# A change to a kernel

A Trainium2 kernel in raw Bass. Each change is traced through the code before it is run; then its result is given, and at the end why.

## The inputs

From the reference program:

~~~python
D_MODEL = 2048
BATCH = 1
SEQ = 128
DEPTH = 1
DEC_BATCH = 1
DEC_SEQ = 256
PAST_LEN = 128
GRID_W = 64
HEAD_DIM = 64
MIX_W = D_MODEL
A_W = 3 * MIX_W // 8
B_W = MIX_W // 4
C_W = MIX_W - A_W - B_W
HA = A_W // HEAD_DIM
HC = C_W // HEAD_DIM
WIN_R = 8
WIN_C = 16
QBLK_C = WIN_C
KBLK_C = 2 * WIN_C
CONV_K = 31
W_RANK = 64
A_RANK = 64
G_RANK = 128
D_FF = 11 * D_MODEL // 4
N_MOD = 6
Q_BLOCK = 128
SPLIT_SIZES = (A_W, A_W, A_W, B_W, B_W, C_W, C_W, C_W, W_RANK, W_RANK, A_RANK, A_RANK, G_RANK)
IN_COLS = 3 * A_W + 2 * B_W + 3 * C_W + 2 * W_RANK + 2 * A_RANK + G_RANK
ATTN_SCALE = HEAD_DIM ** -0.5
DECAY_SCALE = 0.606531
RMS_EPS = 1e-6
LN_EPS = 1e-5
GN_EPS = 64e-5
L2_EPS = 1e-12
MASK_VALUE = -1e30
kernel_name = 'hybrid_diffusion_natten_conformer_rwkv7_step'
~~~

The reference program's inputs, by name, type and shape:

~~~text
x_prompt: float32 [1, 128, 2048]
x_sample: float32 [1, 256, 2048]
cache_k: float32 [1, 1, 128, 12, 64]
cache_v: float32 [1, 1, 128, 12, 64]
state_fwd: float32 [1, 1, 12, 64, 64]
state_bwd: float32 [1, 1, 12, 64, 64]
c: float32 [1, 2048]
c_ctx: float32 [2048]
norm1_g: float32 [1, 2048]
norm2_g: float32 [1, 2048]
w_mod: float32 [1, 2048, 12288]
b_mod: float32 [1, 12288]
w_in: float32 [1, 2048, 6016]
w_out: float32 [1, 2048, 2048]
rpb: float32 [1, 12, 15, 31]
conv_w: float32 [1, 31, 512]
conv_b: float32 [1, 512]
conv_ln_g: float32 [1, 512]
conv_ln_b: float32 [1, 512]
rwkv_w0: float32 [1, 2, 768]
rwkv_w_lora: float32 [1, 2, 64, 768]
rwkv_a0: float32 [1, 2, 768]
rwkv_a_lora: float32 [1, 2, 64, 768]
rwkv_g_lora: float32 [1, 128, 768]
rwkv_k_k: float32 [1, 768]
rwkv_k_a: float32 [1, 768]
rwkv_r_k: float32 [1, 12, 64]
rwkv_ln_g: float32 [1, 768]
rwkv_ln_b: float32 [1, 768]
w_up: float32 [1, 2048, 11264]
ffn_conv_w: float32 [1, 3, 5632]
ffn_conv_b: float32 [1, 5632]
w_down: float32 [1, 5632, 2048]
final_g: float32 [2048]
~~~

## The kernel

This version passes the check below. Parts that the changes do not touch are left out, as marked.

~~~python
from contextlib import ExitStack
import concourse.bass as bass
from concourse import mybir
ALU = mybir.AluOpType
ACT = mybir.ActivationFunctionType
F32 = mybir.dt.float32
F32R = mybir.dt.float32r
AX = mybir.AxisListType
P = 128
D = 2048
KT = D // P
TOK = 3 * P
HD = 64
# ... lines 14 to 31 left out
SCALE = HD ** -0.5
# ... lines 33 to 48 left out
IN_BLOCKS = ([("chan", "q", 256 * j, 256, 2 * j) for j in range(3)]
# ... lines 50 to 53 left out
             + [("chan", "lora", 5632, 256, 0), ("chan", "lora", 5888, 128, 2)]
# ... lines 55 to 109 left out
    return SPLIT[k] if k < N_SPLIT else k - N_SPLIT + P_OUT
FRONT = MOD_END[3] + SPLITS
H_AT = {MOD_END[1] + SPLITS - 1: (0, 1, 2, 3)}
H_AT.update((MOD_END[3] + k, (4 + 2 * k, 5 + 2 * k)) for k in range(2))
LAG_TAKE = SPLITS + 3
BANKS = 6
ITEMS = []
for _acc in ACCS:
    _kind, _what, _c, _w, _j = IN_BLOCKS[_acc[0]]
    _what = "parked" if _acc[1] else _what
    for _s in range(3 if _kind == "tok" else _w // P):
        _eng = "act" if _what in ("parked", "v", "rkv", "glu_b", "lora") else "dve"
        ITEMS.append((_acc, _kind, _what, _j, _s, _eng))
ATT = [(t, h) for t in range(3) for h in range(HA)]
NP = len(ATT) // 2
GROUPS = 3
UNITS = [(0, 0, 0, True), (0, 1, 0, False), (1, 0, 0, True), (2, 1, 0, True), (2, 0, 2, False), (1, 1, 2, False)]
NG = len(UNITS)
NU = GROUPS * NG
FINAL = {1: (0, 0, (0, 1)), 4: (1, 2, (3, 4)), 5: (2, 1, (2, 5))}
# ... lines 130 to 141 stand in the diff
ORDER_POOL = ["F0", "kk", "k0", "TTp", "bon", "Bb", "dP"]
def steps(order, u):
    picked = []
    for step in order:
        v = u + SHIFT.get(step, 1)
        if not 0 <= v < NU:
            continue
        if (step in ("kk", "kkb") and v % NG) or (step in ("k0", "k0b") and (v % NG < NG - 1 or v + 1 == NU)) or (step in ("out", "in") and v % NG != 2) or (step[0] == "F" and v % NG not in FINAL):
            continue
        picked.append((step, v))
    return picked
PERIODS = range(-1, NU + 2)
def unit(v):
    return (v % 2, v // NG, *UNITS[v % NG])
def bank_of(m):
    return 2 + m % BANKS
def evacs(eng, m):
    return sum(1 for it in ITEMS[:m] if it[5] == eng)
def build(nc, a, out):
    ctx = ExitStack()
    with ctx:
# ... lines 163 to 209 left out
        ps_t = ctx.enter_context(nc.psum_tensor("ps", [P, 8 * 512], F32))
        ps = ps_t[:, :].rearrange("p (b n) -> p b n", b=8)
# ... lines 212 to 237 left out
        lora, o = carve(arena, o, 3, TOK)
# ... lines 239 to 256 left out
        par[0], o = carve(wmix, o, 12, HW)
        sraw, o = carve(wmix, o, HW)
        S, o = carve(wmix, o, 2 * 5, CT, HD)
        bonus, o = carve(wmix, o, 2 * NG, HH)
        st6, o = carve(wmix, o, 4, HH)
        kss, o = carve(wmix, o, 3, HH)
        O_MIX = o
        assert o <= 2 * SPLITS * PART, o
        Nm, XT, TTm, ZA, ZU, QT, zrT, bkT, MT, Sh, dP = ([None, None] for _ in range(11))
        ends = []
        for z, region in enumerate((ring, arena)):
            Nm[z], o = carve(region, 2 * PIECE if z == 0 else 0, HH, CHUNK)
            XT[z], o = carve(region, o, 2, 2, P)
            TTm[z], o = carve(region, o, HH, CHUNK)
            ZA[z], o = carve(region, o, HH, 2, HD)
            ZU[z], o = carve(region, o, HH, 2, HD)
            QT[z], o = carve(region, o, 2, CT, CHUNK)
            zrT[z], o = carve(region, o, CT, 2, P)
            bkT[z], o = carve(region, o, 2, CT, P)
            MT[z], o = carve(region, o, 2, CT, HD)
            Sh[z], o = carve(region, o, 2, CT, HD)
            dP[z], o = carve(region, o, 2, CT, HD)
            ends.append(o)
        Am = [None] * 3
        assert ends[0] <= RING * PIECE
        Am[0], ends[0] = carve(ring, 0, HH, 4, CHUNK)
        Am[1], o = carve(arena, ends[1], HH, 4, CHUNK)
        Am[2], o = carve(arena, o, HH, 4, CHUNK)
        par[1], o = carve(arena, o, 12, HW)
        assert o <= O_RKV, (o, O_RKV)
        late = [(ubuf, HW * i) for i in range(2400 // HW)]
        late += [(arena, o + HW * i) for i in range((O_RKV - o) // HW)]
        early_out = [(wmix, HW * i) for i in range(2 * PART // HW)]
        early_out += [(ring, ends[0] + HW * i) for i in range((2 * PIECE - ends[0]) // HW)]
        k2 = late.pop(8)
        Oacc = [carve(*late.pop(0), HW)[0] for t in range(3)]
        sq = [carve(*late.pop(0), HW)[0] for _ in range(2)]
        sout, _ = carve(*late.pop(0), HW)
        eN, b1 = ([carve(*late.pop(0), HW)[0] for z in range(2)] for _ in range(2))
        sqb, _ = carve(*early_out.pop(0), HW)
        kkn = [carve(*at, HW)[0] for at in (early_out.pop(6), early_out.pop(5), k2)]
        eE, eP, eT, kd, btil, ktil, tW, tA = ([carve(*early_out.pop(0), HW)[0] for z in range(2)] for _ in range(8))
# ... lines 299 to 334 left out
        s_vt, s_vc = sem("s_vt"), sem("s_vc")
        s_csig, s_expb = sem("s_csig"), sem("s_expb")
        s_mz = sem("s_mz")
        s_ssq, s_cvr, s_xn, s_xt, s_xc = sem("s_ssq"), sem("s_cvr"), sem("s_xn"), sem("s_xt"), sem("s_xc")
        s_mrow, s_mcT, s_mcol, s_h = sem("s_mrow"), sem("s_mcT"), sem("s_mcol"), sem("s_h")
        s_eact, s_edve = sem("s_eact"), sem("s_edve")
        s_d, s_a = sem("s_d"), sem("s_a")
        s_rpl, s_rdp = sem("s_rpl"), sem("s_rdp")
        s_var, s_root, s_cdiag, s_crow = sem("s_var"), sem("s_root"), sem("s_cdiag"), sem("s_crow")
        s_pad = sem("s_pad")
        s_cbuf, s_cmean, s_ccen, s_csq, s_cvar, s_cn, s_cy = (sem(n) for n in (
            "s_cbuf", "s_cmean", "s_ccen", "s_csq", "s_cvar", "s_cn", "s_cy"))
        s_E0, s_E1, s_Bmask = sem("s_E0"), sem("s_E1"), sem("s_Bmask")
        s_Bm, s_Bh = ([sem(f"{n}{i}") for i in range(3)] for n in ("s_Bm", "s_Bh"))
        s_cache, s_ckt, s_ckc, s_knt, s_knc, s_out = (sem(n) for n in (
            "s_cache", "s_ckt", "s_ckc", "s_knt", "s_knc", "s_out"))
        s_sc, s_sm, s_ex, s_nr, s_pt, s_ptc, s_pv, s_pvc = (sem(n) for n in (
            "s_sc", "s_sm", "s_ex", "s_nr", "s_pt", "s_ptc", "s_pv", "s_pvc"))
        s_rA, s_rAm = sem("s_rA"), sem("s_rAm")
        s_S0, s_sraw, s_sT = sem("s_S0"), sem("s_sraw"), sem("s_sT")
        s_par, s_parf = ([sem(f"{n}{b}") for b in range(2)] for n in ("s_par", "s_parf"))
        s_reW, s_rdP, s_rbon, s_rT0p, s_cc, s_rkd, s_rbp, s_rbq, s_rdQ = (sem(n) for n in (
            "s_reW", "s_rdP", "s_rbon", "s_rT0p", "s_cc", "s_rkd", "s_rbp", "s_rbq", "s_rdQ"))
        (s_rlora, s_rpre, s_rsig, s_rcum, s_rexp, s_rtil, s_rbar, s_rtr, s_rtc, s_rN, s_rNc, s_rT0,
         s_rAV, s_rAVc, s_rX, s_rXm, s_rTp, s_rTu, s_rZU, s_rZUc, s_rQM, s_rQMc, s_rSp, s_rS, s_rO, s_rdone,
         s_fg, s_fy, s_fT, s_fc, s_stT, s_stc, s_stout) = (sem(n) for n in (
             "s_rlora", "s_rpre", "s_rsig", "s_rcum", "s_rexp", "s_rtil", "s_rbar", "s_rtr", "s_rtc", "s_rN", "s_rNc", "s_rT0", "s_rAV", "s_rAVc", "s_rX", "s_rXm", "s_rTp", "s_rTu", "s_rZU",
             "s_rZUc", "s_rQM", "s_rQMc", "s_rSp", "s_rS", "s_rO", "s_rdone", "s_fg", "s_fy", "s_fT", "s_fc",
             "s_stT", "s_stc", "s_stout"))
        s_x2, s_gT, s_grow, s_G, s_gb, s_oc = (sem(n) for n in ("s_x2", "s_gT", "s_grow", "s_G", "s_gb", "s_oc"))
        s_ssq2, s_xn2, s_xtp, s_xts, s_h2 = sem("s_ssq2"), sem("s_xn2"), sem("s_xtp"), sem("s_xts"), sem("s_h2")
        s_gb2 = sem("s_gb2")
        s_uc, s_ucv, s_usg, s_uact = sem("s_uc"), sem("s_ucv"), sem("s_usg"), sem("s_uact")
        s_dc, s_fgl, s_fss, s_yf, s_kt = sem("s_dc"), sem("s_fgl"), sem("s_fss"), sem("s_yf"), sem("s_kt")
        s_fx, s_froot, s_ya = sem("s_fx"), sem("s_froot"), sem("s_ya")
        def toks(t):
            return slice(P * t, P * t + P)
        def half(p):
            return slice(64 * p, 64 * p + 64)
        def closing(gr):
            return min(gr, 1)
        def width(n):
            kind, i, _ = STREAM[n // 2] if n < P_OUT else ("", 0, 0)
            return half_kt(i) * IN_BLOCKS[i][3] if kind == "in" else PART
        def arrived(n):
            w = width(n)
            return ring[:, (n // 2 % RING) * PIECE + (n % 2) * w:(n // 2 % RING) * PIECE + (n % 2 + 1) * w]
        def used(eng, n):
            if n < P_DOWN:
                eng.wait_ge(s_blk, DONE.get(n, n + 1))
# ... lines 385 to 397 left out
        def _(sp):
# ... lines 399 to 422 left out
            def params(gr, rows=range(12)):
                cs = slice(HW * gr, HW * gr + HW)
# ... lines 425 to 429 left out
                for i in rows:
# ... lines 431 to 435 left out
                    ap = src[i].broadcast_to([P, HW]) if i < 7 or i in (9, 10) else src[i]
                    sp.dma_start(par[b][:, i, :], ap).then_inc(s_par[b] if i < 9 else s_parf[b], 16)
            def states(gr):
                for d in range(2):
                    src = a["state_fwd" if d == 0 else "state_bwd"][0, 0, HH * gr:HH * gr + HH]
                    sp.dma_start(sraw[half(d), :].rearrange("p (h k) -> p h k", h=HH),
# ... lines 442 to 454 left out
            for gr in range(GROUPS):
                sp.wait_ge(s_stc, gr + 1)
                for d in range(2):
                    dst = out["new_state_fwd" if d == 0 else "new_state_bwd"][0, 0, HH * gr:HH * gr + HH]
                    sp.dma_start(dst.rearrange("h v k -> v h k"),
                                 sout[half(d), :].rearrange("p (h k) -> p h k", h=HH)).then_inc(s_stout, 16)
# ... lines 461 to 463 left out
                if gr == 0:
                    sp.wait_ge(s_rbon, NG)
                    sp.wait_ge(s_rlora, NG)
                    sp.wait_ge(s_fy, 3)
                    sp.wait_ge(s_fg, 3)
                    for i in range(3):
                        if i:
                            sp.wait_ge(s_rlora, NG + 3 + i)
# ... lines 472 to 480 left out
            for done in (s_rtc, s_rpl, s_rbon, s_rdP):
# ... lines 482 to 515 left out
            for t in range(3):
                dst = out["y_prompt"][0] if t == 0 else out["y_sample"][0, P * (t - 1):P * t]
                for c, scaled in enumerate((s_ya, s_yf)):
                    sp.wait_ge(scaled, t + 1)
                    sp.dma_start(dst[:, DOWN_W * c:DOWN_W * (c + 1)], x3[:, t, DOWN_W * c:DOWN_W * (c + 1)]).then_inc(s_out, 16)
# ... lines 521 to 523 left out
        def _(pool):
# ... lines 525 to 578 left out
            idb = idc.unsqueeze(1).broadcast_to([P, HH, CHUNK])
# ... lines 580 to 587 left out
            def rwkv_step(u, step, v):
                z, gr, t, d, s0, first = unit(v)
# ... lines 590 to 593 left out
                elif step == "bon":
# ... lines 595 to 597 left out
                    pool_tt(sqb, rkv[:, t, HW * gr:HW * gr + HW], kd[z], ALU.mult).then_inc(s_rbq, 1)
                    pool.wait_ge(s_rbq, v + 1)
                    pool_tt(sqb, sqb, par[gr % 2][:, 6, :], ALU.mult).then_inc(s_rbp, 1)
                elif step == "dP":
                    pool.wait_ge(s_rexp, 2 * v + 2)
# ... lines 603 to 605 left out
                    for k in range(2):
                        if k:
                            pool.wait_ge(s_rdQ, v + 1)
                        for p in range(2):
                            hp = p ^ k
                            src = eT[z][half(p), :].rearrange("p (i a c) -> p i a c", i=CT, a=2)[:, :, hp, :]
                            last = pool_tt(dP[z][half(hp), p, :, :], src,
                                           consts[half(p), C_ID + 64 * p:C_ID + 64 * p + 64].unsqueeze(1).broadcast_to([HD, CT, HD]), ALU.mult)
                        last.then_inc((s_rdQ, s_rdP)[k], 1)
                    pool.wait_ge(s_rdP, v + 1)
                elif step == "F0":
                    root(st6[:, 3, :])
                elif step == "TTp":
                    if v >= 2:
                        pool.wait_ge(s_rZU, v - 1)
                    nc.gpsimd.tensor_copy(TTm[z], idb).then_inc(s_rT0p, 1)
                elif step == "Bb":
                    pool.wait_ge(s_rtil, 2 * v + 2)
                    pool.wait_ge(s_rexp, 2 * v + 2)
                    if v >= 2:
                        pool.wait_ge(s_rZU, v - 1)
                    nc.gpsimd.tensor_copy(ZA[z][:, :, 0, :], eE[z].rearrange("p (h c) -> p h c", h=HH))
# ... lines 628 to 640 left out
        def _(pe):
            mm, tr = nc.tensor.matmul, nc.tensor.transpose
            def three(o_, lh, ll, rh, rl, start, stop):
                mm(o_, lh, rh, start=start, stop=False)
                mm(o_, lh, rl, start=False, stop=False)
                return mm(o_, ll, rh, start=False, stop=stop)
# ... lines 647 to 653 left out
            for g, rows in enumerate((2 * KT, 128, 124, 100, 88)):
                tr(ps[:, g, 0:rows], vrow[0:rows, g, :], ident[0:rows, 0:rows]).then_inc(s_vt, 1)
            def turn_x(t):
                pe.wait_ge(s_xn, t + 1)
                for g in range(4):
# ... lines 659 to 662 left out
                    for j in range(4):
                        last = tr(ps[:, bank, toks(j)], xn[:, t, toks(4 * g + j)], ident)
                    last.then_inc(s_xt, 1)
            def mod_part(n, i, p):
# ... lines 667 to 671 left out
                for g in range(MG):
                    last = mm(ps[32 * g:32 * g + 2, i % 2, 0:BLK], c2_t[:, 2 * q:2 * q + 2], w_raw[:, g, :], start=(q == 0), stop=(q == KT - 1))
                last.then_inc(s_blk, 1)
            def mod_cols(i):
                pe.wait_ge(s_mrow, i + 1)
                for j in range(2):
                    last = mm(ps[:, i % 2, BLK + 2 * MG * j:BLK + 2 * MG * (j + 1)], modrow(i)[:, toks(j)],
                              ident.rearrange("p (g b) -> p g b", g=MG)[:, :, 0:2], start=True, stop=True)
                last.then_inc(s_mcT, 1)
            def in_part(n, j, p):
# ... lines 682 to 694 left out
                for s in range(tiles):
                    for k in range(kq):
                        q = kq * (2 * p + n % 2) + k
                        at = dict(start=(q == 0 or (parked and q == KP)), stop=(q == KT - 1 or (parked and q == KP - 1)))
# ... lines 699 to 728 left out
            for i, c0 in enumerate((2 * KT, 5 * KT)):
                last = tr(ps[0:2 * KT, 4, toks(i)], modcol[:, c0:c0 + KT, :].rearrange("p k g -> p (k g)"), ident)
            last.then_inc(s_gT, 1)
            def cached(b):
# ... lines 733 to 737 left out
                for i in range(3):
                    last = tr(ps[:, 5, toks(i)], ck[:, toks(3 * b + i)], ident)
                last.then_inc(s_ckt, 1)
            def conv_mean():
                pe.wait_ge(s_cbuf, 1)
                for t in range(BT):
                    last = mm(ps[:, 5, 0:CW], consts[:, C_MEAN:C_MEAN + P], cbuf[:, t, :], start=(t == 0), stop=(t == BT - 1))
                last.then_inc(s_cmean, 1)
                for i in range(6):
                    last = tr(ps[:, 2 + i // 3, toks(i % 3)], qkT[:, 6 + i, 0:P], ident)
                last.then_inc(s_knt, 1)
            def conv_var():
                pe.wait_ge(s_csq, 1)
                pe.wait_ge(s_ckc, 2)
                for t in range(BT):
                    last = mm(ps[0:1, 5, 0:CW], consts[:, C_MEAN:C_MEAN + 1], csq[:, t, :], start=(t == 0), stop=(t == BT - 1))
                last.then_inc(s_cvar, 1)
            def conv_cols():
                pe.wait_ge(s_cvr, 1)
                for i, at in enumerate((0, P + PADC, 2 * P + PADC)):
                    last = mm(ps[:, 5, i:i + 1], crow[0:1, at:at + P], consts[0:1, C_BONES:C_BONES + 1], start=True, stop=True)
                last.then_inc(s_cvar, 1)
            def conv_rows():
                pe.wait_ge(s_cdiag, 1)
                for t in range(3):
                    last = mm(ps[:, 5, toks(t)], consts[:, C_MEAN:C_MEAN + P], cdiag[:, t, :], start=True, stop=True)
                last.then_inc(s_crow, 1)
            def scores(m):
# ... lines 766 to 775 left out
                if t == 0:
                    for r, b in zip(rows, banks):
                        mm(ps[:, b, 0:P], qkT[r, i, toks(t)], qkT[r, 6 + i, 0:P], start=True, stop=True).then_inc(s_sc, 1)
                else:
                    for k, b in enumerate(banks):
                        mm(ps[:, b, 0:2 * P], ident, Bm[:, 2 * i + k, 4 - 2 * t:8 - 2 * t, :].rearrange("p r c -> p (r c)"), start=True, stop=False)
                    for r, b in zip(rows, banks):
                        mm(ps[:, b, 0:2 * P], qkT[r, i, toks(t)], qkT[r, 6 + i, P:TOK], start=False, stop=True)
                    for r, b in zip(rows, banks):
                        mm(ps[:, b, 2 * P:TOK], qkT[r, i, toks(t)], ckT[r, i, :], start=True, stop=True).then_inc(s_sc, 1)
            def turn(u):
# ... lines 787 to 792 left out
                for k in range(1 if t == 0 else 3):
                    last = tr(ps[:, 2 + u % 2, toks(k)], ss[:, u % 4, toks(k)], ident)
                last.then_inc(s_pt, 1)
            def pv(m):
# ... lines 797 to 805 left out
                for k, vv in enumerate(keys):
                    for hp in range(2):
                        h = h0 + hp
                        last = mm(ps[half(hp), pv_bank(m), 0:P], vv[:, HD * h:HD * h + HD], PT[:, hp, toks(k)], start=(k == 0), stop=(k == len(keys) - 1))
# ... lines 810 to 813 left out
                if m == 0:
                    conv_mean()
                if m >= 2:
                    pv(m - 2)
                if 1 <= m <= NP:
                    turn(2 * m - 2)
                    turn(2 * m - 1)
                if m in (1, 2):
                    cached(m - 1)
                if m == 3:
                    conv_var()
                if m == 4:
                    conv_cols()
                if m == 6:
                    conv_rows()
            pe.wait_ge(s_pvc, len(ATT) // 2)
            incl = [consts[:, C_M4 + 512 * d + P:C_M4 + 512 * d + 2 * P] for d in range(2)]
            pe.wait_ge(s_cc, 2)
            def rwkv_step(u, step, v):
                z, gr, t, d, s0, first = unit(v)
# ... lines 834 to 840 stand in the diff
                        pe.wait_ge(s_rNc, v + 1)
                        if v >= 2:
                            pe.wait_ge(s_rdone, v - 1)
                    else:
                        pe.wait_ge(s_rTu, LEVELS * v + l)
                    for i in range(CT):
                        for pair in (((0, 0), (1, 1)), ((1, 0), (0, 1))):
                            for k in range(2):
                                for c, hp in pair:
                                    h = 2 * i + hp
                                    at = slice(P * k + HD * i, P * k + HD * i + HD)
                                    if k == 0:
                                        mm(ps[half(hp), 4 * z + c, at], Nm[z][half(c), h, :], TTm[z][half(c), h, :], start=True, stop=True)
                                    else:
                                        last = mm(ps[half(hp), 4 * z + c, at], TTm[z][half(c), h, :], ident[half(c), half(c)], start=True, stop=True)
                    last.then_inc(s_rX, 1)
                elif step[0] == "T":
                    pe.wait_ge(s_rXm, LEVELS * v + l + 1)
                    for i in range(CT):
                        for hp, c in ((0, 0), (1, 1), (1, 0), (0, 1)):
                            last = mm(ps[half(c), 4 * z + hp, HD * i:HD * i + HD], XT[z][half(hp), c, 1, HD * i:HD * i + HD],
                                      XT[z][half(hp), c, 0, HD * i:HD * i + HD], start=True, stop=True)
                    last.then_inc(s_rTp, 1)
                elif step == "ZU":
                    pe.wait_ge(s_rTu, LEVELS * (v + 1))
                    pe.wait_ge(s_rpl, v + 1)
                    pe.wait_ge(s_rAVc, v + 1)
                    for h in range(HH):
                        for c in range(2):
                            last = mm(ps[half(c), 4 * z, toks(h)], TTm[z][half(c), h, :], ZA[z][half(c), h, :, :].rearrange("p a b -> p (a b)"),
                                      start=True, stop=True)
                    last.then_inc(s_rZU, 1)
                elif step == "QMq":
                    pe.wait_ge(s_rZUc, v + 1)
                    pe.wait_ge(s_rAm, v + 1)
                    for i in range(CT):
                        for c, hp in ((0, 0), (1, 1), (1, 0), (0, 1)):
                            mm(ps[half(hp), 4 * z + c, HD * i:HD * i + HD], ZU[z][half(c), 2 * i + hp, 0, :], Am[v % 3][half(c), 2 * i + hp, 1, :],
                               start=True, stop=True)
                elif step == "QMms":
                    pe.wait_ge(s_rZUc, v + 1)
                    for i in range(CT):
                        for pair in (((0, 0), (1, 1)), ((1, 0), (0, 1))):
                            for k in range(3):
                                for p, hp in pair:
                                    c, r, h = half(p), half(hp), 2 * i + hp
                                    hs = slice(HD * h, HD * h + HD)
                                    m_, s_ = (slice(q + HD * i, q + HD * i + HD) for q in (P, 2 * P))
                                    if k == 0:
                                        mm(ps[r, 4 * z + p, m_], ZU[z][c, h, 0, :], Bbar[z][c, hs], start=True, stop=True)
                                    elif k == 1:
                                        mm(ps[r, 4 * z + p, s_], Bbar[z][c, hs], ZU[z][c, h, 1, :], start=True, stop=False)
                                    else:
                                        last = mm(ps[r, 4 * z + p, s_], Kbar[z][c, hs], vals[c, hs], start=False, stop=True)
                    last.then_inc(s_rQM, 1)
                elif step[0] == "S":
                    c = l if d == 0 else 1 - l
                    if l == 0:
                        pe.wait_ge(s_rQMc, v + 1)
                        pe.wait_ge(s_S0, 2 * gr + 1 + (v % NG >= 2))
                        if v:
                            pe.wait_ge(s_rS, 2 * v)
                        pe.wait_ge(s_rAVc, v + 1)
                    else:
                        pe.wait_ge(s_rS, 2 * v + 1)
                    for h in range(HH):
# ... lines 907 to 928 stand in the diff
                    pe.wait_ge(s_par[pb], 16 * 10 * (gr // 2 + 1))
                    if v:
                        pe.wait_ge(s_rAm, v)
                    for c in range(2):
                        for q, r in ((0, half(d)), (1, half(1 - d))):
                            mm(ps[half(c), 2 + q, 0:HW], ident[r, r], par[pb][r, 2 * q + d, :], start=True, stop=False)
                    for q, r in ((0, half(d)), (1, half(1 - d))):
                        for c in range(2):
                            last = mm(ps[half(c), 2 + q, 0:HW], lora[r, q, P * t + CHUNK * c:P * t + CHUNK * (c + 1)], par[pb][r, 7 + q, :], start=False, stop=True)
                    last.then_inc(s_rlora, 1)
                elif step == "cum":
                    pe.wait_ge(s_rsig, v + 1)
                    for c in range(2):
                        mm(ps[half(c), 2, 0:HW], incl[d][half(c), half(c)], tW[z][half(c), :], start=True, stop=True)
                    for c in range(2):
                        last = mm(ps[half(1 - c), 3, 0:HW], consts[half(c), C_BONES + CHUNK * c:C_BONES + CHUNK * (c + 1)], tW[z][half(c), :],
                                  start=True, stop=True)
                    last.then_inc(s_rcum, 1)
                elif step == "tr":
                    pe.wait_ge(s_rtil, 2 * v + 1)
                    pe.wait_ge(s_rexp, 2 * v + 2)
                    for i in range(CT):
                        tr(ps[:, 2, toks(2 * i)], eE[z][:, toks(i)], ident)
                        last = tr(ps[:, 2, toks(2 * i + 1)], eP[z][:, toks(i)], ident)
                    last.then_inc(s_rtr, 1)
                    pe.wait_ge(s_rtil, 2 * v + 2)
                    for i in range(CT):
                        tr(ps[:, 3, toks(i)], btil[z][:, toks(i)], ident)
                        last = tr(ps[:, 3, toks(CT + i)], ktil[z][:, toks(i)], ident)
                    last.then_inc(s_rtr, 1)
                elif step == "A":
                    pe.wait_ge(s_rtc, v + 1)
                    for i in range(CT):
                        for c0 in range(2):
                            for q in range(2):
                                for hp in ((0, 1) if c0 == 0 else (1, 0)):
                                    c = half(hp ^ c0)
                                    o_ = ps[c, 2 + hp, 2 * P * i + P * q:2 * P * i + P * q + P]
                                    last = mm(o_, bkT[z][half(hp), q, i, c], zrT[z][half(hp), i, :, c], start=True, stop=True)
                    last.then_inc(s_rA, 1)
                elif step == "Nt":
                    pe.wait_ge(s_rtc, v + 1)
                    if v >= 2:
                        pe.wait_ge(s_rdone, v - 1)
                    for i in range(CT):
                        for hp, c in ((0, 0), (1, 1), (1, 0), (0, 1)):
                            last = mm(ps[half(c), 4 * z + hp, HD * i:HD * i + HD], zrT[z][half(hp), i, 0, half(c)], bkT[z][half(hp), 0, i, half(c)],
                                      start=True, stop=True)
                    last.then_inc(s_rN, 1)
                elif step == "AV":
# ... lines 979 to 981 left out
                    for h in range(HH):
                        for c in range(2):
                            last = mm(ps[half(c), 6, HW + HD * h:HW + HD * h + HD], Am[v % 3][half(c), h, 2, :], vals[half(c), HD * h:HD * h + HD],
                                      start=True, stop=True)
                    last.then_inc(s_rAV, 1)
                elif step == "out":
# ... lines 988 to 990 left out
                    for dd in range(2):
                        for i in range(CT):
                            last = mm(ps[half(dd), 7, toks(i)], S[:, 5 * dd + 2, i, :], ident, start=True, stop=True)
                    last.then_inc(s_stT, 1)
                elif step == "in":
                    pe.wait_ge(s_sraw, 32 * (gr + 1))
                    pe.wait_ge(s_stc, gr + 1)
                    for dd in range(2):
                        if dd:
                            pe.wait_ge(s_sT, 2 * gr + 1)
                        for i in range(CT):
                            last = mm(ps[:, 7, (CT * dd + i) * HD:(CT * dd + i + 1) * HD], sraw[half(dd), toks(i)],
                                      ident[half(dd), half(dd)], start=True, stop=True)
                        last.then_inc(s_sT, 1)
                elif step == "F1":
# ... lines 1006 to 1010 left out
                    mm(ps[:, 7, 0:HW], lora[:, 2, toks(FINAL[v % NG][1])], par[closing(gr)][:, 11, :], start=True, stop=True).then_inc(s_fg, 1)
                elif step == "F2":
                    w_, t_, _ = FINAL[v % NG]
                    pe.wait_ge(s_fy, 3 * gr + w_ + 1)
                    for i in range(CT):
                        last = tr(ps[:, 7, toks(CT + i)], Oacc[t_][:, toks(i)], ident)
# ... lines 1017 to 1034 left out
            early_tiles = {(NU, "QMms"): [(0, 0)], (NU, "S0"): [(0, 1)], (NU, "S1"): [(0, 2)], (NU, "F2"): [(1, 0), (1, 1), (1, 2)],
                           (NU + 1, "F1"): [(2, 0)], (NU + 1, "F2"): [(2, 1), (2, 2)]}
            for u in PERIODS:
                for step, v in steps(ORDER_PE, u):
# ... lines 1039 to 1047 left out
            def turn2(q):
# ... lines 1049 to 1051 left out
                for k in range(4 * q, 4 * q + 4):
                    last = tr(ps[:, 6 + q % 2, toks(k % 4)], xn2[:, 0, toks(k)], ident)
                last.then_inc(s_xtp, 1)
                for j in range(2):
                    if q:
                        pe.wait_ge(s_hms, 4 * (q - 1) + 2 * j + 2)
                    for k in range(2):
                        for t in range(2):
                            last = tr(ps[:, 4 + j, P * (2 * k + t):P * (2 * k + t + 1)], xn2[:, 1 + t, toks(4 * q + 2 * j + k)], ident)
# ... lines 1061 to 1082 left out
            def down_tile(q, f, t):
                w_hi, w_lo = parts(P_DOWN + q * FT + f, 1)
                z = (q * FT + f) % 3
                for c in range(2):
                    cs = slice(512 * c, 512 * c + 512)
# ... lines 1088 to 1113 left out
        def _(ac):
# ... lines 1115 to 1131 left out
            def h_hi(j):
                ac.wait_ge(s_mcol, 2 if j < PAIRS // 2 else 4)
                ac.wait_ge(s_hm, j + 1)
                for k in (2 * j, 2 * j + 1):
                    for g, cols in ((0, slice(0, P)), (1, slice(P, TOK))):
# ... lines 1137 to 1150 left out
            def take_items(b):
                for m, (n, kind, what, j, s, eng) in enumerate(ITEMS):
# ... lines 1153 to 1167 left out
                    else:
                        f = (ACT.Tanh, ACT.Copy, ACT.Sigmoid)[j + s]
                        if j + s == 1:
                            AC(lora[half(1), 1, :], ps[half(0), bank_of(m), 0:TOK], f)
                            AC(lora[half(0), 1, :], ps[half(1), bank_of(m), 0:TOK], f).then_inc(s_eact, 1)
                        else:
                            AC(lora[:, j + s, :], ps[:, bank_of(m), 0:TOK], f).then_inc(s_eact, 1)
# ... lines 1175 to 1241 left out
            def rwkv_step(u, step, v):
                z, gr, t, d, s0, first = unit(v)
                y = 1 - z
                l = int(step[1]) if step[1:].isdigit() else 0
                if step[0] == "X":
                    ac.wait_ge(s_rX, LEVELS * v + l + 1)
                    AC(XT[z].rearrange("p b k c -> p b (k c)"), ps[:, 4 * z:4 * z + 2, 0:2 * P], ACT.Copy).then_inc(s_rXm, 1)
                elif step == "tanh":
                    ac.wait_ge(s_rlora, v + 1)
                    AC(tW[z], ps[:, 2, 0:HW], ACT.Tanh, scale=0.5)
                    AC(tA[z], ps[:, 3, 0:HW], ACT.Tanh, scale=0.5).then_inc(s_rsig, 1)
                elif step == "eW":
                    ac.wait_ge(s_rsig, v + 1)
# ... lines 1255 to 1257 left out
                elif step == "exps":
# ... lines 1259 to 1261 left out
                    ac.wait_ge(s_rcum, v + 1)
                    AC(eP[z], ps[:, 2, 0:HW], ACT.Exp, scale=-DECAY / 2, bias=expb[:, 2 + d:3 + d])
                    AC(eN[z], ps[:, 2, 0:HW], ACT.Exp, scale=DECAY / 2, bias=expb[:, 4 + d:5 + d]).then_inc(s_rexp, 1)
                elif step == "eT":
                    for c in range(2):
                        last = AC(eT[z][half(c), :], ps[half(1 - c), 3, 0:HW], ACT.Exp, scale=-DECAY / 2, bias=expb[half(1 - c), 6:7])
                    last.then_inc(s_rexp, 1)
                elif step == "tr":
                    ac.wait_ge(s_rtr, 2 * v + 1)
# ... lines 1271 to 1273 left out
                    ac.wait_ge(s_rtr, 2 * v + 2)
                    AC(bkT[z].rearrange("p q i c -> p (q i c)"), ps[:, 3, :], ACT.Copy).then_inc(s_rtc, 1)
                elif step == "AV":
                    ac.wait_ge(s_rAV, v + 1)
                    AC(ZA[z][:, :, 1, :], ps[:, 6, HW:2 * HW].rearrange("p (h c) -> p h c", h=HH), ACT.Copy).then_inc(s_rAVc, 1)
                elif step == "ZU":
                    ac.wait_ge(s_rZU, v + 1)
                    AC(ZU[z].rearrange("p h a c -> p (h a c)"), ps[:, 4 * z, :], ACT.Copy).then_inc(s_rZUc, 1)
                elif step == "out":
# ... lines 1283 to 1285 left out
                    AC(sout, ps[:, 7, 0:HW], ACT.Copy).then_inc(s_stc, 1)
                elif step == "F2":
                    w_, t_, _ = FINAL[v % NG]
                    ac.wait_ge(s_fT, 3 * gr + w_ + 1)
                    AC(yh[:, 10 + CT * gr:10 + CT * (gr + 1), toks(t_)], ps[:, 7, HW:2 * HW].rearrange("p (i c) -> p i c", i=CT),
                       ACT.Copy).then_inc(s_fh, 1)
            for u in PERIODS:
# ... lines 1293 to 1297 left out
                for step in steps(ORDER_ACT, u):
                    rwkv_step(u, *step)
                    if step == ("tr", 0):
                        ac.wait_ge(s_cn, 3)
                        conv_out()
                    if step == ("ZU", NU - 1):
                        ac.wait_ge(s_rTu, LEVELS * NU)
# ... lines 1305 to 1380 left out
            for t in range(3):
                for c in range(2):
                    ac.wait_ge(s_dc, 6 + 2 * t + c + 1)
                    cs = slice(DOWN_W + 512 * c, DOWN_W + 512 * c + 512)
# ... lines 1385 to 1390 left out
        def _(dv):
# ... lines 1392 to 1452 left out
            def h_mod(half_):
                ks = slice(KT // 2 * half_, KT // 2 * (half_ + 1))
# ... lines 1455 to 1457 left out
                for k in range(ks.start, ks.stop):
                    for g, cols in ((0, slice(0, P)), (1, slice(P, TOK))):
# ... lines 1460 to 1462 left out
            def h_lo(j):
# ... lines 1464 to 1466 left out
                for k in (2 * j, 2 * j + 1):
                    for g, cols in ((0, slice(0, P)), (1, slice(P, TOK))):
# ... lines 1469 to 1561 left out
            def key_squares(gr, t):
                link(V.tensor_tensor(kkn[t], rkv[:, t, 768 + HW * gr:768 + HW * gr + HW], par[gr % 2][:, 4, :], ALU.mult))
                link(V.tensor_tensor(sq[t % 2], kkn[t], kkn[t], ALU.mult))
                link(V.tensor_reduce(kss[:, t, :], sq[t % 2].rearrange("p (h c) -> p h c", h=HH), AX.X, ALU.add))
# ... lines 1566 to 1569 left out
            def key_unit(tiles):
                take_root()
                for t in tiles:
                    k = kkn[t].rearrange("p (h c) -> p h c", h=HH)
                    last = V.scalar_tensor_tensor(k, k, 0.5, kss[:, t, :].unsqueeze(2).broadcast_to([P, HH, HD]), ALU.mult, ALU.mult)
# ... lines 1575 to 1619 left out
            def heads(ap):
                return ap.rearrange("p (h c) -> p h c", h=HH)
# ... lines 1622 to 1624 left out
            def rwkv_step(u, step, v):
                z, gr, t, d, s0, first = unit(v)
                y = 1 - z
                pb = gr % 2
                l = int(step[1]) if step[1:].isdigit() else 0
                def part(t, q):
                    return rkv[:, t, q + HW * gr:q + HW * gr + HW]
                if step == "T0i":
                    first_level = s2c[:, d].bitcast(mybir.dt.int32).unsqueeze(1).unsqueeze(1).broadcast_to([P, 2, CT, CHUNK])
                    dv.wait_ge(s_rA, v + 1)
                    dv.wait_ge(s_rT0p, v + 1)
                    V.copy_predicated(TTm[z].rearrange("p (i a) c -> p a i c", a=2), first_level,
                                      ps[:, 2:4, :].rearrange("p a (i m c) -> p a i m c", i=CT, m=4)[:, :, :, 0, :]).then_inc(s_rT0, 1)
                elif step == "Nt":
                    dv.wait_ge(s_rN, v + 1)
                    V.tensor_tensor(Nm[z].rearrange("p (i a) c -> p a i c", a=2), ps[:, 4 * z:4 * z + 2, 0:P].rearrange("p a (i c) -> p a i c", i=CT),
                                    m4c[:, 1 - d, 0, :].unsqueeze(1).unsqueeze(1).broadcast_to([P, 2, CT, CHUNK]), ALU.mult).then_inc(s_rNc, 1)
                elif step[0] == "T":
                    level = xmc[:, LEVELS * d + l, :].bitcast(mybir.dt.int32).unsqueeze(1).unsqueeze(1).broadcast_to([P, 2, CT, CHUNK])
                    dv.wait_ge(s_rTp, LEVELS * v + l + 1)
                    V.copy_predicated(TTm[z].rearrange("p (i a) c -> p a i c", a=2), level, ps[:, 4 * z:4 * z + 2, 0:P].rearrange("p a (i c) -> p a i c", i=CT)).then_inc(s_rTu, 1)
                elif step == "QM":
                    dv.wait_ge(s_rdP, v + 1)
                    dv.wait_ge(s_rQM, v + 1)
                    q_, m_, s_ = (ps[:, 4 * z:4 * z + 2, P * k:P * k + P].rearrange("p c (i t) -> p c i t", i=CT) for k in range(3))
                    V.tensor_tensor(QT[z], q_, zrT[z][:, :, 1, :].rearrange("p i (c t) -> p c i t", c=2), ALU.add)
                    V.tensor_tensor(MT[z], m_, dP[z], ALU.add)
                    V.tensor_copy(Sh[z], s_).then_inc(s_rQMc, 1)
                    if v % NG == 0:
                        for dd in range(2):
                            last = V.memset(S[:, 5 * dd, :, :], 0.0)
                        last.then_inc(s_S0, 1)
                elif step[0] == "S":
                    c = l if d == 0 else 1 - l
                    dv.wait_ge(s_rQMc, v + 1)
                    dv.wait_ge(s_rSp, 2 * v + l + 1)
                    V.tensor_tensor(S[:, 5 * d + s0 + l + 1], Sh[z][:, c], ps[:, 6, P * l:P * l + P].rearrange("p (i c) -> p i c", i=CT),
                                    ALU.add).then_inc(s_rS, 1)
                elif step == "O":
                    dv.wait_ge(s_rO, v + 1)
                    if first:
# ... lines 1666 to 1674 stand in the diff
                    dv.wait_ge(s_par[pb], 16 * 10 * (gr // 2 + 1))
                    key_squares(gr, 1)
                    key_root(kss[:, 1, :])
                    key_scale(gr)
                elif step == "kkb":
                    key_unit((1,))
                elif step == "k0":
                    dv.wait_ge(s_par[1 - pb], 16 * 10 * ((gr + 1) // 2 + 1))
                    key_squares(gr + 1, 0)
                    key_squares(gr + 1, 2)
                    key_root(kss[:, 0::2, :])
                elif step == "k0b":
                    key_unit((0, 2))
                elif step == "b":
                    dv.wait_ge(s_rsig, v + 1)
                    if v >= 2:
                        dv.wait_ge(s_rpl, v - 1)
                        dv.wait_ge(s_rQM, v - 1)
                        dv.wait_ge(s_rbp, v - 1)
                    at = mark(V.scalar_tensor_tensor(kd[z], tA[z], 1.0, par[pb][:, 5, :], ALU.subtract, ALU.mult))
# ... lines 1695 to 1699 left out
                elif step == "til":
                    dv.wait_ge(s_rkd, v + 1)
                    dv.wait_ge(s_rexp, 2 * v + 1)
                    link(V.tensor_tensor(eE[z], eE[z], eP[z], ALU.mult))
                    V.tensor_tensor(eP[z], part(t, 0), eP[z], ALU.mult).then_inc(s_rtil, 1)
                    V.tensor_tensor(btil[z], b1[z], eN[z], ALU.mult)
                    V.tensor_tensor(ktil[z], kd[z], eN[z], ALU.mult).then_inc(s_rtil, 1)
# ... lines 1707 to 1710 left out
                elif step == "Am":
                    dv.wait_ge(s_rA, v + 1)
                    for hp in range(2):
                        last = V.tensor_tensor(Am[v % 3].rearrange("p (i a) m c -> p a i (m c)", a=2)[:, hp, :, CHUNK:],
                                               ps[:, 2 + hp, :].rearrange("p (i x) -> p i x", i=CT)[:, :, CHUNK:],
                                               m4c[:, d, 1:, :].rearrange("p m c -> p (m c)").unsqueeze(1).broadcast_to([P, CT, 3 * CHUNK]), ALU.mult)
                    last.then_inc(s_rAm, 1)
                elif step == "in":
                    dv.wait_ge(s_sT, 2 * gr + 2)
                    for dd in range(2):
                        last = V.tensor_copy(S[:, 5 * dd, :, :], ps[:, 7, P * dd:P * dd + P].rearrange("p (i c) -> p i c", i=CT))
                    last.then_inc(s_S0, 1)
                else:
                    w_, t_, pair = FINAL[v % NG]
                    O = Oacc[t_]
                    if step == "F0":
                        link(V.tensor_reduce(st6[:, 2, :], heads(O), AX.X, ALU.add))
                        link(V.scalar_tensor_tensor(heads(O), st6[:, 2, :].unsqueeze(2).broadcast_to([P, HH, HD]), -1.0 / HD, heads(O), ALU.mult, ALU.add))
                        link(V.tensor_tensor(sq[1], O, O, ALU.mult))
                        link(V.tensor_reduce(st6[:, 3, :], heads(sq[1]), AX.X, ALU.add))
                        ask_root(V.tensor_scalar(st6[:, 3, :], st6[:, 3, :], 1.0 / HD, 64e-5, ALU.mult, ALU.add))
                        b_ = [bonus[:, (NG * gr + k) % (2 * NG), :] for k in pair]
                        link(V.tensor_tensor(st6[:, 0, :], b_[0], b_[1], ALU.add))
                    elif step == "F1a":
                        V.tensor_tensor(heads(sq[1]), heads(part(t_, 1536)), st6[:, 0, :].unsqueeze(2).broadcast_to([P, HH, HD]), ALU.mult)
                        take_root()
                        link(V.tensor_tensor(heads(O), heads(O), st6[:, 3, :].unsqueeze(2).broadcast_to([P, HH, HD]), ALU.mult))
                    elif step == "F1b":
                        dv.wait_ge(s_parf[closing(gr)], 16 * 3 * (1 + gr // 2))
                        link(V.tensor_tensor(O, O, par[closing(gr)][:, 9, :], ALU.mult))
                        link(V.tensor_tensor(O, O, par[closing(gr)][:, 10, :], ALU.add))
                        link(V.tensor_tensor(O, O, sq[1], ALU.add))
                        dv.wait_ge(s_fg, 3 * gr + w_ + 1)
                        V.tensor_tensor(O, O, ps[:, 7, 0:HW], ALU.mult).then_inc(s_fy, 1)
                    else:
                        dv.wait_ge(s_fh, 3 * gr + w_ + 1)
                        ydst = slice(10 + CT * gr, 10 + CT * (gr + 1))
                        V.tensor_tensor(yl[:, ydst, toks(t_)], ps[:, 7, HW:2 * HW].rearrange("p (i c) -> p i c", i=CT),
                                        yh[:, ydst, toks(t_)].bitcast(F32), ALU.subtract).then_inc(s_fc, 1)
            for u in PERIODS:
                for step in steps(ORDER_DVE, u):
                    if (u, step[0]) in ((NU, "F1a"), (NU, "O"), (NU + 1, "F1a")):
                        lo(P_OUT + ((NU, "F1a"), (NU, "O"), (NU + 1, "F1a")).index((u, step[0])))
# ... lines 1754 to 1756 left out
            def residual(j):
                used(dv, P_OUT + OUT_PARTS * (j + 1) - 1)
                for t in range(3):
                    n = 3 * j + t
                    cs = slice(OUT_W * j, OUT_W * j + OUT_W)
# ... lines 1762 to 1779 left out
            def xn2_part(q):
                cs = slice(512 * q, 512 * q + 512)
# ... lines 1782 to 1837 left out
            def residual2(q, t):
                tmp2 = ytmp1 if q == 0 else ytmp2
                w = 256 if q == 0 else 512
                for c in range(2):
                    n = 6 * q + 2 * t + c
                    for e in range(512 // w):
                        cs = slice(DOWN_W * q + 512 * c + w * e, DOWN_W * q + 512 * c + w * (e + 1))
# ... lines 1845 to 1894 left out
def _constants():
    import numpy as np
    j, t = np.meshgrid(np.arange(P), np.arange(P), indexing="ij")
    same = (j // CHUNK) == (t // CHUNK)
    cols = [np.eye(P)]
    for before in ((j < t), (j > t)):
# ... lines 1901 to 1904 left out
    for d in range(2):
        for l in range(LEVELS):
            n = 2 << l
            pair = (j // (2 * n)) == (t // (2 * n))
            a, b = (j // n) % 2, (t // n) % 2
            cols.append(pair & ((a == 0) & (b == 1) if d == 0 else (a == 1) & (b == 0)))
# ... lines 1911 to 1935 left out
~~~

## The check

Each version is built for the chip and then run in the instruction-level simulator with its race detector on. The run must end, and the outputs must be finite and agree with the reference within bounds. A version can fail by a data race, a semaphore race, a deadlock, NaN or inf, wrong values, a read of memory that it has not written, or a refusal by the build. The simulator fills memory that was never written with NaN and refuses most reads of bytes that still belong to an earlier tile.

## Change 1, to the kernel above

~~~diff
--- before.py
+++ after.py
@@ -130,12 +130,12 @@
 HH = HC // GROUPS
 HW = HH * HD
 CT = HW // P
-SHIFT = dict(ZU=-1, QMq=-1, QMms=-1, QM=-1, S0=-1, S1=-1, O=-1, F0=-2, F1=-2, F1a=-2, F1b=-2, F2=-2, out=0)
+SHIFT = dict(ZU=-1, QMq=-1, QMms=-1, QM=-1, S0=-1, S1=-1, O=-1, OL0=-1, OL1=-1, OS=-1, F0=-2, F1=-2, F1a=-2, F1b=-2, F2=-2, out=0)
 SHIFT["in"] = 0
 SHIFT["bon"] = SHIFT["AV"] = 0
 SHIFT.update((f"{x}{l}", 0) for x in "XT" for l in range(LEVELS))
-ORDER_PE = ["ZU", "X0", "lora", "QMq", "T0", "QMms", "X1", "cum", "T1", "S0", "X2", "S1", "T2",
-           "F1", "O", "out", "X3", "AV", "tr", "T3", "in", "F2", "X4", "A", "T4", "Nt"]
+ORDER_PE = ["ZU", "X0", "lora", "QMq", "T0", "QMms", "X1", "cum", "T1", "S0", "OL0", "X2", "S1", "OL1", "T2",
+           "F1", "OS", "out", "AV", "X3", "tr", "T3", "in", "F2", "X4", "A", "T4", "Nt"]
 ORDER_ACT = ["ZU", "X0", "tanh", "X1", "eW", "exps", "X2", "eT", "X3", "out", "AV", "tr", "X4", "F2"]
 ORDER_DVE = ["F0", "kk", "k0", "T0", "F1a", "QM", "kkb", "k0b", "T1", "S0", "bon", "b", "S1", "T2", "til",
             "F1b", "T3", "O", "in", "T0i", "T4", "Nt", "Am", "F2"]
@@ -834,7 +834,7 @@
                 y = 1 - z
                 pb = gr % 2
                 vals = rkv[:, t, 1536 + HW * gr:1536 + HW * gr + HW]
-                l = int(step[1]) if step[1:].isdigit() else 0
+                l = int(step[-1]) if step[-1].isdigit() else 0
                 if step[0] == "X":
                     if l == 0:
                         pe.wait_ge(s_rT0, v + 1)
@@ -907,22 +907,21 @@
                         r, i = half(h % 2), h // 2
                         last = mm(ps[r, 6, P * l + HD * i:P * l + HD * i + HD], MT[z][r, c, i, :], S[r, 5 * d + s0 + l, i, :], start=True, stop=True)
                     last.then_inc(s_rSp, 1)
-                elif step == "O":
+                elif step[:2] == "OL":
                     pe.wait_ge(s_rQMc, v + 1)
+                    for h in (2 * l, 2 * l + 1):
+                        hs = slice(HD * h, HD * h + HD)
+                        for m, values in ((1, ZU[z][:, h, 1, :]), (3, vals[:, hs])):
+                            for c in range(2):
+                                mm(ps[half(c), 4 * z, hs], Am[v % 3][half(c), h, m, :], values[half(c)], start=(m == 1), stop=(m == 3))
+                elif step == "OS":
                     pe.wait_ge(s_rS, 2 * v + 1)
-                    for h in range(HH):
-                        r, i = half(h % 2), h // 2
-                        hs = slice(HD * h, HD * h + HD)
-                        for c in range(2):
-                            mm(ps[half(c), 4 * z, hs], Am[v % 3][half(c), h, 1, :], ZU[z][half(c), h, 1, :], start=True, stop=False)
-                        for c in range(2):
-                            mm(ps[half(c), 4 * z, hs], Am[v % 3][half(c), h, 3, :], vals[half(c), hs], start=False, stop=(c != h % 2))
-                        for c in (h % 2, 1 - h % 2):
-                            s = c if d == 0 else 1 - c
-                            if c == h % 2:
-                                mm(ps[half(c), 4 * z, hs], QT[z][r, c, i, :], S[r, 5 * d + s0 + s, i, :], start=False, stop=True)
-                            else:
-                                last = mm(ps[half(c), 4 * z + 1, HD * i:HD * i + HD], QT[z][r, c, i, :], S[r, 5 * d + s0 + s, i, :],
+                    for i in range(CT):
+                        for pair in (((0, 0), (1, 1)), ((0, 1), (1, 0))):
+                            for r, c in pair:
+                                h = 2 * i + r
+                                s = c if d == 0 else 1 - c
+                                last = mm(ps[half(c), 4 * z + 1, HD * h:HD * h + HD], QT[z][half(r), c, i, :], S[half(r), 5 * d + s0 + s, i, :],
                                           start=True, stop=True)
                     last.then_inc(s_rO, 1)
                 elif step == "lora":
@@ -1666,9 +1665,7 @@
                         link(V.tensor_copy(Oacc[t], ps[:, 4 * z, 0:HW]))
                     else:
                         link(V.tensor_tensor(Oacc[t], Oacc[t], ps[:, 4 * z, 0:HW], ALU.add))
-                    for c in range(2):
-                        dst = Oacc[t][half(c), :].rearrange("p (i a x) -> p i a x", i=CT, a=2)[:, :, 1 - c, :]
-                        last = V.tensor_tensor(dst, dst, ps[half(c), 4 * z + 1, 0:P].rearrange("p (i x) -> p i x", i=CT), ALU.add)
+                    last = V.tensor_tensor(Oacc[t], Oacc[t], ps[:, 4 * z + 1, 0:HW], ALU.add)
                     last.then_inc(s_rdone, 1)
                     dv.wait_ge(s_rdone, v + 1)
                 elif step == "kk":
~~~

### Trace

1. Hunks in order.
 - `SHIFT` gains `OL0`, `OL1`, `OS` at -1.
 - `ORDER_PE` splits `O` into `OL0` (after `S0`), `OL1` (after `S1`) and `OS` (after `F1`), and puts `AV` before `X3`.
 - `l` on the PE comes from `step[-1]`.
 - The PE `O` branch becomes `OL` (bank `4 * z`, reading Am, ZU, vals) and `OS` (bank `4 * z + 1`, columns 0:256, reading QT, S). `s_rO` is incremented at the end of `OS`.
 - The DVE `O` step adds all of `ps[:, 4 * z + 1, 0:HW]` in one instruction on 128 partitions, replacing two half-partition adds.

2. Constants. `IN_BLOCKS` and the left-out lines fix HC: C_W = 2048 - 768 - 512 = 768, so HC = 12, HH = 4, HW = 256, CT = 2. NG = 6 and NU = 18. `OL0` covers heads 0 and 1, and `OL1` covers heads 2 and 3, so all four heads are written once.

3. Step selection. Does `steps` hand the right v to the new names? In period u, v = u - 1 for OL0, OL1 and OS. The filters name only kk, k0, out, in and F, so none of them drops the new steps. At u = 0, v = -1 is skipped; at u = 18, v = 17 runs. DVE `O` keeps shift -1 and runs for the same 18 units, so `s_rO` reaches v + 1 once per unit.

4. Dispatch and `l`. X0..X4, T0..T4, S0 and S1 give the same digit as before. F1 and F2 give 1 and 2, as `step[1:]` did. `OS` has first letter O, so `step[0] == "S"` does not take it; `out` has `step[:2]` equal to "ou". Dispatch is sound.

5. OL ordering. For v = 0 in period 1, z = 0: `pe.wait_ge(s_rQMc, v + 1)` waits for the DVE's reads of banks 0 and 1, so the QMq/QMms contents are free to overwrite. `QMq` already waited for `s_rAm` at v + 1 and `s_rZUc` at v + 1, so Am and ZU are ready. X2 and T2 between the pieces serve unit u, in banks 4 and 5.

6. OL accumulation. Per head the order is m = 1 for c = 0, 1 with start, then m = 3 for c = 0, 1 without. The Trainium skill's PSUM page says a start clears the written bits over the bank times the written quadrants. Head 1's start comes after head 0's group has closed, and nothing accumulates on head 0 later, since the state term now goes to the other bank. Sums are right. Row tile c writes only partitions `half(c)` of bank 4z, so one quadrant has one row tile.

7. OS inputs. `pe.wait_ge(s_rS, 2 * v + 1)` covers slot s0 + 1, written by DVE S0; slot s0 was awaited by PE `S0`. QT was written before `s_rQMc`. For h = 2i + r the operand is `QT[z][half(r), c, i, :]` with `S[half(r), ..., i, :]`, which matches the old `r, i = half(h % 2), h // 2`. Columns `HD * h` run 0..255, matching the DVE's read. The arithmetic is the old sum in a different place.

8. OS row tiles. Which row tile writes which quadrants of bank 4z + 1? For i = 0 the order is:
 - (r, c) = (0, 0): rows 0-63, output partitions 0-63, columns 0:64.
 - (1, 1): rows 64-127, output partitions 64-127, columns 64:128.
 - (0, 1): rows 0-63, output partitions 64-127, columns 0:64.
 - (1, 0): rows 64-127, output partitions 0-63, columns 64:128.
 
 Then i = 1 repeats this at columns 128:256. Partitions 64-127 of one bank are thus written by row tile 64 in the second matmul and by row tile 0 in the third; partitions 0-63 by row tile 64 in the fourth and by row tile 0 in the next trip's first.

9. Does queue order close that? The PSUM page states that different row tiles may not access the same PSUM bank at the same time and that software must synchronise them. It measures two TensorE writes from different row tiles into one bank × quadrant as raising the collision error at four or more fp32 columns, and these are 64 columns wide. The TensorE page has matmuls on different row groups running concurrently, a few ns apart in start. Completion in program order does not separate their write windows.

10. Is there a wait between them? The body of `OS` holds none: the only wait is the one on `s_rS` ahead of the loops, and `then_inc(s_rO, 1)` comes after all eight. The removed code sent r == c to bank 4z and r != c to bank 4z + 1, so each quadrant of each bank took one row tile. QMq, X, T, A and Nt pick the bank from the row tile (`4 * z + c` beside `half(c)`, `2 + hp` beside `half(hp)`). Step `in`, where both row tiles write bank 7, has `pe.wait_ge(s_sT, 2 * gr + 1)` between them. `OS` has neither device, so the conflict stands in every unit, beginning with v = 0.

11. `AV` before `X3`. AV of unit u writes bank 6, columns 256:512, while DVE S1 of unit u - 1 reads bank 6, columns 128:256. Formerly X3 waited for DVE T2, which follows S1 on the DVE. `OS` waits only for S0's increment. The lines opening the AV branch (979 to 981) are left out, so whether they wait for `s_rS` at 2v cannot be told; this remains open and is not needed for the finding.

12. Deadlock through the move? ACT's X3 needs PE X3, which now follows `out` and `AV`; ACT's `AV` and `out` come after ACT X3. No printed wait makes PE `AV` depend on those ACT steps of the same period. PE `in` follows X3 and waits for `s_stc`. No cycle appears.

13. DVE `O`. Each instruction has one PSUM operand and Oacc in SBUF; the first is wrapped in `link` before the second reads Oacc. `last.then_inc(s_rdone, 1)` follows the whole read, and `Nt` for v + 2 waits for `s_rdone` at v + 1 before reusing the bank. Legal and ordered.

14. Forecast. The values are computed correctly and the build has no printed ground to refuse. The certain fault is `OS`: matmuls from two row tiles into the same quadrants of bank 4z + 1 with no wait between, a PSUM conflict met at the first unit. The moved `AV` is a possible second of the same kind. A data race is expected.

Verdict before the run: it fails with a data race (chance of passing: 10 in 100).

### Result

The version failed with a data race.

~~~text
PsumBankConflict: PSUM bank conflict (core 0): PE WRITE(ps) and the earlier PE WRITE(ps) both use PSUM bank 1, partitions 64-95, and nothing orders them: the earlier instruction is PE instruction #3603 and engine PE is only synchronized with PE instructions through #3581. PSUM collision: two Tensor Engine matmuls from different row tiles (stationary operands at SBUF partitions 64 and 0, tiling mode 64x64) write the same PSUM bank quadrant (partitions 64-127 and 64-127) without ordering. The PE array runs different row tiles of one tiling mode concurrently; on trn2 this is NRT error 1004 (PSUM_COLLISION) at 4 or more fp32 columns per matmul and silently wrong sums at 1-2 columns.
Prior Instruction I-5417 :  PE Matmult out=[dt.float32@ps_set+262720:[[4096, 64], [1, 64]]] in=[dt.float32@w_mix_set+531136:[[8192, 64], [1, 64]], dt.float32@ring_set+530560:[[8192, 64], [1, 64]]] start_tensor_calc=True stop_tensor_calc=True tile_size=(64, 64) tile_position=(64, 64) 
Current Instruction I-5418 :  PE Matmult out=[dt.float32@ps_set+262656:[[4096, 64], [1, 64]]] in=[dt.float32@w_mix_set+6848:[[8192, 64], [1, 64]], dt.float32@ring_set+6272:[[8192, 64], [1, 64]]] start_tensor_calc=True stop_tensor_calc=True tile_size=(64, 64) tile_position=(0, 64) 
~~~

## Trying a fix

Steps 8 to 10 found it. I-5417, position (64, 64), is pair (1, 1) and I-5418, position (0, 64), is pair (0, 1), both in `OS` at i = 0. Bank 1 is `4 * z + 1`. A completion wait must part the pairs. Step 11's `AV` order is also secured.

~~~diff
--- before.py
+++ after.py
@@ -917,6 +917,8 @@
                 elif step == "OS":
                     pe.wait_ge(s_rS, 2 * v + 1)
-                    for i in range(CT):
-                        for pair in (((0, 0), (1, 1)), ((0, 1), (1, 0))):
+                    for k, pair in enumerate((((0, 0), (1, 1)), ((0, 1), (1, 0)))):
+                        if k:
+                            pe.wait_ge(s_crow, v + 2)
+                        for i in range(CT):
                             for r, c in pair:
                                 h = 2 * i + r
@@ -924,5 +926,5 @@
                                 last = mm(ps[half(c), 4 * z + 1, HD * h:HD * h + HD], QT[z][half(r), c, i, :], S[half(r), 5 * d + s0 + s, i, :],
                                           start=True, stop=True)
-                    last.then_inc(s_rO, 1)
+                        last.then_inc((s_crow, s_rO)[k], 1)
                 elif step == "lora":
                     pe.wait_ge(s_par[pb], 16 * 10 * (gr // 2 + 1))
@@ -977,4 +979,6 @@
                 elif step == "AV":
                     pe.wait_ge(s_rAm, v + 1)
+                    if v:
+                        pe.wait_ge(s_rS, 2 * v)
                     if v:
                         pe.wait_ge(s_rS, 2 * v)
~~~

Each quadrant of bank `4 * z + 1` takes one row tile before the wait and the other after it. `s_crow` serves again, so no semaphore is added: `conv_rows` raises it once, each unit once more, hence `v + 2`; a wait for its first count is undisturbed by later increments. The `AV` wait names a DVE step ahead of the T2 that X3 awaits, so it adds no cycle. A left-out use of `s_crow` is the main risk. Chance of passing: 84 in 100.

The patched version passed the check.

The pass confirms that the wait between the two pairs of `OS` cures the conflict in the simulator; the patched version was not run on a chip. `OL`, the later `OS` and the single DVE add stay. Given up is the overlap of the pairs. "Must part the pairs" is too strong: separate banks for the row tiles would also do. The `AV` hunk secured nothing new: its unchanged lines already hold `if v:` and `pe.wait_ge(s_rS, 2 * v)`, and the added lines only repeat them.

## Why change 1 failed

The deciding rule, stated by the PSUM page of the Trainium skill and by the message alike, is that different row tiles of one tiling mode may not write one bank × quadrant at the same time; software must order them. Before the change, the bank in `O` followed from whether the row tile equalled `c`, so each quadrant of each bank took one row tile.

A chip would be harmed: 64 columns exceed the four at which page and message give error 1004.

The trace in hindsight. Steps 8 to 10 decided it. Step 3's "name only kk, k0, out, in and F" is false: the filter also lists `"kkb"` and `"k0b"`; the conclusion holds. Step 2's "`IN_BLOCKS` and the left-out lines fix HC" is only half right: no printed line of `IN_BLOCKS` gives HC. The kernel's own HC line is left out, and the printed inputs give `HC = C_W // HEAD_DIM`, 768 / 64 = 12. Step 11 left open whether `AV` waits for `s_rS` at `2 * v`. The unchanged lines of the last patch show that it does, so DVE `S1` of the previous unit has read bank 6 before `AV` writes it. The moved `AV` is therefore not the second fault that step 14 held possible. The pass bears out step 12: no deadlock came, even with the added waits.

To carry over. When matmuls on different row tiles are regrouped, list for each PSUM bank and quadrant the stationary operand's start partition of every write. Two writes with different starts in one tiling mode need a wait on completion between them, direct or through another engine, or an explicit drain, or else separate banks or quadrants.
